# A change to a kernel

A Trainium2 kernel in raw Bass. Each change is traced through the code before it is run; then its result is given, and at the end why.

## The inputs

From the reference program:

~~~python
D_MODEL = 1024
BATCH = 1
SEQ = 512
DEPTH = 1
N_FOURIER_GROUPS = 4
FOURIER_GROUP_DIM = 128
FOURIER_WIDTH = N_FOURIER_GROUPS * FOURIER_GROUP_DIM
DIL_PATTERNS = ((128, 1), (512, 4), (2048, 16))
N_DIL_GROUPS = 3
HEADS_PER_DIL_GROUP = 4
DIL_HEAD_DIM = 64
DIL_HEADS = N_DIL_GROUPS * HEADS_PER_DIL_GROUP
DIL_WIDTH = DIL_HEADS * DIL_HEAD_DIM
DIL_OUT_WIDTH = HEADS_PER_DIL_GROUP * DIL_HEAD_DIM
MEM_LEN = 256
MEM_HEADS = 4
MEM_HEAD_DIM = 128
MEM_WIDTH = MEM_HEADS * MEM_HEAD_DIM
N_BRANCHES = 3
COL_A_END = FOURIER_WIDTH
COL_B_END = COL_A_END + 3 * DIL_WIDTH
COL_C_END = COL_B_END + MEM_WIDTH
COL_TOTAL = COL_C_END + N_BRANCHES * D_MODEL
REL_BUCKETS = 32
REL_MAX_DIST = 1024
PEER_HEADS = 8
PEER_KEYS = 128
PEER_EXPERTS = PEER_KEYS * PEER_KEYS
PEER_QUERY_DIM = 128
PEER_HALF = PEER_QUERY_DIM // 2
PEER_TOPK = 16
PEER_CHUNK = 128
ALPHA = (2.0 * DEPTH) ** 0.25
BETA = (8.0 * DEPTH) ** -0.25
LN_EPS = 1e-5
NEG_INF = -1e30
_drawn_inputs = setup_inputs
def setup_inputs(seed: int = 0) -> dict:
    key = jax.random.key(seed)
    ks = jax.random.split(key, 24)
    f32 = jnp.float32
    def nrm(k, shape, scale):
        return jax.random.normal(k, shape, f32) * scale
    return {
        "x": nrm(ks[0], (BATCH, SEQ, D_MODEL), 1.0),
        "mem": nrm(ks[1], (BATCH, MEM_LEN, D_MODEL), 1.0),
        "rel_bias": nrm(ks[2], (REL_BUCKETS, DIL_HEADS), 0.5),
        "ln0_g": 1.0 + nrm(ks[3], (D_MODEL,), 0.02),
        "ln0_b": nrm(ks[4], (D_MODEL,), 0.02),
        "w_in": nrm(ks[5], (DEPTH, D_MODEL, COL_TOTAL), D_MODEL ** -0.5),
        "b_in": nrm(ks[6], (DEPTH, COL_TOTAL), 0.02),
        "w_a": nrm(ks[7], (DEPTH, FOURIER_WIDTH, D_MODEL), FOURIER_WIDTH ** -0.5),
        "w_b": nrm(ks[8], (DEPTH, DIL_OUT_WIDTH, D_MODEL), DIL_OUT_WIDTH ** -0.5),
        "w_c": nrm(ks[9], (DEPTH, MEM_WIDTH, D_MODEL), MEM_WIDTH ** -0.5),
        "w_mem_kv": nrm(ks[10], (DEPTH, D_MODEL, 2 * MEM_WIDTH), D_MODEL ** -0.5),
        "w_o": nrm(ks[11], (DEPTH, D_MODEL, D_MODEL), BETA * D_MODEL ** -0.5),
        "ln1_g": 1.0 + nrm(ks[12], (DEPTH, D_MODEL), 0.02),
        "ln1_b": nrm(ks[13], (DEPTH, D_MODEL), 0.02),
        "w_pq": nrm(ks[14], (DEPTH, D_MODEL, PEER_HEADS * PEER_QUERY_DIM), D_MODEL ** -0.5),
        "sub_keys1": nrm(ks[15], (DEPTH, PEER_KEYS, PEER_HALF), PEER_HALF ** -0.5),
        "sub_keys2": nrm(ks[16], (DEPTH, PEER_KEYS, PEER_HALF), PEER_HALF ** -0.5),
        "u_tab": nrm(ks[17], (DEPTH, PEER_EXPERTS, D_MODEL), D_MODEL ** -0.5),
        "v_tab": nrm(ks[18], (DEPTH, PEER_EXPERTS, D_MODEL), BETA),
        "ln2_g": 1.0 + nrm(ks[19], (DEPTH, D_MODEL), 0.02),
        "ln2_b": nrm(ks[20], (DEPTH, D_MODEL), 0.02),
    }
def setup_inputs(seed=0):
    import zlib
    import numpy as np
    out = dict(_drawn_inputs(seed))
    spreads = {}
    factors = {'b_in': 3.191, 'ln2_g': 2.836, 'ln2_b': 2.949}
    for name, (base, spread) in spreads.items():
        noise = np.random.default_rng([zlib.crc32(name.encode()), seed]).standard_normal(out[name].shape)
        drawn = base * np.exp(spread * noise) if base else spread * noise
        out[name] = __import__('jax').numpy.asarray(drawn.astype(out[name].dtype))
    for name, factor in factors.items():
        out[name] = (out[name] * factor).astype(out[name].dtype)
    return out
~~~

## The kernel

This version passes the check below. Parts that the changes do not touch are left out, as marked.

~~~python
from contextlib import ExitStack
import math
import numpy as np
import concourse.bass as bass
from concourse import mybir
F32 = mybir.dt.float32
F32R = mybir.dt.float32r
F16 = mybir.dt.float16
U32 = mybir.dt.uint32
I32 = mybir.dt.int32
ALU = mybir.AluOpType
ACT = mybir.ActivationFunctionType
AX = mybir.AxisListType
P = 128
# ... lines 15 to 18 left out
GT = 2
GW = GT * P
DK = D // P
MEM = 256
CHUNK = 256
# ... lines 24 to 28 left out
HD = 64
# ... lines 30 to 35 left out
ALPHA = 2.0 ** 0.25
EPS = 1e-5
RSQRT_GUESS = float(0x5F3759DF)
HEADS = 8
TOPK = 16
KEYS = 128
# ... lines 42 to 44 left out
GATHER = (0, 1)
DENSE = (2, 3)
DN = len(DENSE) * HEADS
GN = len(GATHER) * HEADS
STEPS = DN + GN
ROWS = 5
TAB_RING = 3
KEY_ROWS = KEYS
CHUNKS = 2
CW = KEYS // CHUNKS
BT = 8
BATCHES = GW // BT
LAG = TOPK + 9
PAIRS_IN = GN * TOPK + LAG
TOP_AT = 6
GATE_UP = 2.0 ** 15
# ... lines 61 to 70 stand in the diff
SPLIT = list(QK) + list(QC)
PAIRS = TILES * DIL_HEADS
BRANCH_ORDER = [(2 * jj + i, b) for jj in range(DK // 2) for b in range(3) for i in range(2)]
BRANCH_AT = {key: n for n, key in enumerate(BRANCH_ORDER)}
SIGS = 4
# ... lines 76 to 83 left out
def x_pairs(c, b):
    return chunk_pairs(c) + X_PAIRS[c] * b // BATCHES
def v_pairs(c, i):
    return x_pairs(c, BATCHES) + V_PAIRS[c] * i // CW
class Units:
    def __init__(self):
        self.index, self.bank, self.reader, self.ordinal, self.before = {}, {}, {}, {}, {}
        self.emptied = {"act": 0, "dve": 0}
        self.owner = [None] * BANKS
        self.turn = 0
    def add(self, key, reader, bank=None, width=1):
        if bank is None:
            bank, self.turn = self.turn, (self.turn + 1) % BANKS
        self.before[key] = {self.owner[b] for b in range(bank, bank + width)} - {None}
        for b in range(bank, bank + width):
            self.owner[b] = key
        self.index[key], self.bank[key], self.reader[key] = len(self.index), bank, reader
        self.emptied[reader] += 1
        self.ordinal[key] = self.emptied[reader]
# ... lines 103 to 114 left out
def query_units(g):
# ... lines 116 to 120 left out
    return out + score_units(g, HEADS - 1)
def tail_units():
    first, second = gate_units(0), gate_units(1)
    return (first + out_units(0) + second[:EARLY_NEXT] + query_units(0) + second[EARLY_NEXT:] + out_units(1)
            + query_units(1))
def dense_units():
    out = []
    for e in range(CW):
# ... lines 129 to 136 stand in the diff
                out.append((("S", (c + 1) * CW + i), "act"))
    return out
def plan():
    u = Units()
# ... lines 141 to 172 left out
    for i in range(PAIRS + 1):
        if i + 1 < PAIRS:
            u.add(("S0", i + 1), "act", bank=2 * ((i + 1) % 2), width=2)
        if i == PAIRS:
            for n, (key, reader) in enumerate(tail[:EARLY_GATES]):
                u.add(key, reader, bank=n)
        if i >= 1:
            u.add(("O", i - 1), "dve", bank=6 + i % 2)
        if i < PAIRS:
            u.add(("T0", i), "act", bank=4)
            u.add(("T1", i), "dve", bank=5)
# ... lines 184 to 195 stand in the diff
def chunk_of(key):
    what, g = key[0:2]
    if what == "h1T":
        return None
# ... lines 200 to 206 left out
def chunk_plan():
# ... lines 208 to 217 left out
    for key, _ in tail_units():
# ... lines 219 to 223 left out
    for i, (key, last) in enumerate(c):
        slot = i % RING if i < late else (i - late) % LATE_RING
        loads[slot] = loads.get(slot, 0) + 1
        out.append((key, last, slot, held.get(slot), 16 * loads[slot]))
        held[slot] = last
    return out, late
def build(nc, x, mem, rel_bias, ln0_g, ln0_b, w_in, b_in, w_a, w_b, w_c, w_mem_kv, w_o,
          ln1_g, ln1_b, w_pq, sub_keys1, sub_keys2, u_tab, v_tab, ln2_g, ln2_b,
# ... lines 232 to 237 stand in the diff
    units, (chunks, late) = plan(), chunk_plan()
    chunk_at = {c[0]: c for c in chunks}
    ctx = ExitStack()
    with ctx:
        def sb(name, shape, dt=F32):
            return ctx.enter_context(nc.sbuf_tensor(name, shape, dt))
        def sem(name):
            return ctx.enter_context(nc.semaphore(name))
# ... lines 246 to 254 left out
        arena = sb("arena", [P, 186 * K])
        def at(kb, size):
            return arena[:, kb * K:(kb + size) * K]
# ... lines 258 to 264 left out
        part = at(84, 3).rearrange("p (b s) -> p b s", b=2)
        qT = at(61, 3).rearrange("p (b s) -> p b s", b=2)
        scores = [at(170, 16).rearrange("p (s k) -> p s k", s=GN), at(88, 16).rearrange("p (s k) -> p s k", s=DN)]
        u_ring = at(104, 4 * ROWS).rearrange("p (j d) -> p j d", j=ROWS)
        v_ring = at(124, 4 * ROWS).rearrange("p (j d) -> p j d", j=ROWS)
        ut_ring = at(144, 4 * TAB_RING).rearrange("p (j k e) -> p j k e", j=TAB_RING, k=DK)
        vt_ring = at(156, 4 * TAB_RING).rearrange("p (j d) -> p j d", j=TAB_RING)
        acts = at(40, 64).rearrange("p (e t) -> p e t", e=CW)
# ... lines 273 to 281 stand in the diff
        kT = at(138, 4).rearrange("p (t s) -> p t s", t=4)
        vm = at(142, 4).rearrange("p (m n) -> p m n", m=2)
        v_sb = at(94, 12).rearrange("p (r n) -> p r n", r=TILES)
        B0 = DIL_HEADS * TABLES * P
        bias = arena[:, 66 * K:66 * K + B0].rearrange("p (h j m) -> p h j m", h=DIL_HEADS, j=TABLES)
        prob = at(84, 8).rearrange("p (b k) -> p b k", b=2)
        probT = at(178, 8).rearrange("p (b j q) -> p b j q", b=2, j=8)
        zaT = at(66, 8).rearrange("p (g s) -> p g s", g=4)
# ... lines 290 to 298 left out
        h_back = u_ring[:, 0:GT, :]
# ... lines 300 to 303 left out
        early = sb("early", [P, 768 + 256 + 128 + 128 + 12])
# ... lines 305 to 319 left out
        iota_f, iota_u = sb("iota_f", [P, TOPK]), sb("iota_u", [P, TOPK], U32)
        iota_x = sb("iota_x", [P, KEYS, BT], F16)
        e12 = sb("e12", [P, 2, TOPK])
        keys_of = sb("keys_of", [P, 2, DN, TOPK])
        experts = sb("experts", [P, GN, TOPK], U32)
        neg_max = sb("neg_max", [P, STEPS])
        gate, gate_sum = sb("gate", [P, STEPS, TOPK]), sb("gate_sum", [P, STEPS])
# ... lines 327 to 336 stand in the diff
        gain_in, ln2_in = sem("gain_in"), sem("ln2_in")
        onehot_in, mask_in, chan_in, fourier_in = sem("onehot_in"), sem("mask_in"), sem("chan_in"), sem("fourier_in")
        beta_out, beta_copied, bias_in = sem("beta_out"), sem("beta_copied"), sem("bias_in")
        ring_in = [sem(f"ring_in{j}") for j in range(RING)]
        full = sem("psum_full")
        emptied = {"act": sem("act_emptied"), "dve": sem("dve_emptied")}
        consts = sem("consts")
        split_ready = sem("split_ready")
        h0_ready, h1_ready = sem("h0_ready"), sem("h1_ready")
        nm_ready, exp_ready, prob_ready = sem("nm_ready"), sem("exp_ready"), sem("prob_ready")
        dve_step = sem("dve_step")
        u_landed = [sem(f"u_landed{j}") for j in range(ROWS)]
        v_landed = [sem(f"v_landed{j}") for j in range(ROWS)]
        u_used, v_used = sem("u_used"), sem("v_used")
        ut_landed = [sem(f"ut_landed{j}") for j in range(TAB_RING)]
        vt_landed = [sem(f"vt_landed{j}") for j in range(TAB_RING)]
        vt_used = sem("vt_used")
# ... lines 354 to 361 stand in the diff
        def two_banks(key, lo, hi):
            b = units.bank[key]
            return ps[:, b:b + 2, :].rearrange("p a b -> p (a b)")[:, lo:hi]
        def wait_full(eng, key):
            eng.wait_ge(full, units.index[key] + 1)
        def wait_done(eng, key):
            eng.wait_ge(emptied[units.reader[key]], units.ordinal[key])
# ... lines 369 to 388 left out
        def _(sp):
            row = lambda a: a.rearrange("(a n) -> a n", a=1).broadcast_to([P, D])
            sp.dma_start(mem_sb, mem[0].rearrange("(m p) d -> p m d", p=P)).then_inc(mem_in, 16)
            def load(i):
                key, _, slot, before, _ = chunks[i]
                what, n = key[0:2]
                if before is not None:
                    wait_full(sp, before)
                dst = slot01[:, slot] if slot < 2 else slot23[:, slot - 2]
                cols = slice(n * CHUNK, (n + 1) * CHUNK)
# ... lines 399 to 402 left out
            for r in range(TILES):
                sp.dma_start(h[:, r, :], x_rows[r]).then_inc(x_in, 16)
            for i in range(1, 5):
                load(i)
            wait_full(sp, ("beta", 5))
            sp.dma_start(cos_t, c_cos.rearrange("(r p) s -> p r s", p=P)).then_inc(fourier_in, 16)
            sp.dma_start(sin_t, c_sin.rearrange("(r p) s -> p r s", p=P)).then_inc(fourier_in, 16)
            for i in range(5, 8):
                load(i)
            sp.wait_ge(beta_out, 16)
# ... lines 413 to 416 left out
            wait_full(sp, ("z", 2 * QK[-1] + 1))
            sp.wait_ge(beta_copied, 16)
# ... lines 419 to 424 left out
            wait_full(sp, ("Yo", 1, DK - 1, 2))
            def u_table(e):
                if e >= TAB_RING:
                    wait_full(sp, ("S", e - TAB_RING))
                sp.dma_start(ut_ring[:, e % TAB_RING], u_cols[e]).then_inc(ut_landed[e % TAB_RING], 16)
            def v_table(e):
                if e >= TAB_RING:
                    sp.wait_ge(vt_used, e - TAB_RING + 1)
                sp.dma_start(vt_ring[:, e % TAB_RING, :], v_tab[0, e * KEYS:(e + 1) * KEYS, :]
                             ).then_inc(vt_landed[e % TAB_RING], 16)
            for e in range(TAB_RING):
                u_table(e)
            sp.wait_ge(h1_ready, TILES)
            sp.dma_start(h_kept.rearrange("p (r d) -> p r d", r=GT), h[:, GT:TILES, :]).then_inc(h_out, 16)
# ... lines 439 to 452 stand in the diff
            for n, t in enumerate(GATHER):
                sp.wait_ge(out_ready, n + 1)
                sp.dma_start(out_rows[t], h[:, t, :]).then_inc(out_stored, 16)
            for n, t in enumerate(DENSE):
                sp.wait_ge(out_ready, GT + n + 1)
                sp.dma_start(out_rows[t], h_back[:, n, :]).then_inc(out_stored, 16)
            sp.wait_ge(out_stored, 16 * TILES)
        @block.gpsimd
        def _(pool):
# ... lines 462 to 464 left out
            nc.gpsimd.iota(iota_w, [[1, KEYS], [0, BT]], base=0, channel_multiplier=0).then_inc(consts, 1)
# ... lines 466 to 469 left out
            nc.gpsimd.tensor_copy(iota_x[:], iota_w).then_inc(consts, 1)
# ... lines 471 to 477 left out
            pool.dma_start(gains[:, 0, :], row(ln0_g).broadcast_to([P, D])).then_inc(gain_in, 16)
            pool.dma_start(gains[:, 1, :], row(ln0_b).broadcast_to([P, D])).then_inc(gain_in, 16)
            pool.dma_start(chan, c_chan).then_inc(chan_in, 16)
            v_lo = VV[0] * CHUNK
            pool.dma_start(v_bias, row(b_in[0, v_lo:v_lo + 768]).broadcast_to([P, 768])).then_inc(chan_in, 16)
# ... lines 483 to 485 left out
            pool.dma_start(gains[:, 0, :], row(ln1_g[0]).broadcast_to([P, D])).then_inc(gain_in, 16)
            pool.dma_start(gains[:, 1, :], row(ln1_b[0]).broadcast_to([P, D])).then_inc(gain_in, 16)
# ... lines 488 to 511 left out
        def _(pe):
# ... lines 513 to 519 left out
            def mm(dst, lhsT, rhs, start, stop):
                return nc.tensor.matmul(dst, lhsT, rhs, start=start, stop=stop, skip_group_check=True)
            def product(key, dst, pairs):
                begin(key)
                for n, (lhsT, rhs) in enumerate(pairs):
                    last = mm(dst, lhsT, rhs, n == 0, n == len(pairs) - 1)
                last.then_inc(full, 1)
            def transposes(key, srcs):
                begin(key)
                for n, src in enumerate(srcs):
                    last = nc.tensor.transpose(bank(key, n * P, (n + 1) * P), src, ident[:])
                last.then_inc(full, 1)
# ... lines 532 to 570 left out
            for r in range(TILES):
                for gg in range(2):
                    key = ("PQ", r, gg)
                    begin(key)
                    for g in range(2):
                        last = mm(bank(key, g * 256, (g + 1) * 256), zaT[:, 2 * gg + g, r * P:(r + 1) * P], chan,
                                  True, True)
                    last.then_inc(full, 1)
            wait_done(pe, ("PQ", TILES - 1, 1))
            pe.wait_ge(fourier_in, 32)
            for g in range(4):
                key = ("Y", g)
                begin(key)
                for lo, table, part_of in ((0, cos_t, pq[:, :, g, 0:P]), (EVEN, sin_t, pq[:, :, g, P:2 * P])):
                    for r in range(TILES):
                        last = mm(bank(key, lo, lo + table.shape[2]), part_of[:, r, :], table[:, r, :],
                                  r == 0, r == TILES - 1)
                last.then_inc(full, 1)
            def project_split(n):
                pe.wait_ge(split_ready, 2 * (1 + SPLIT.index(n // 2) + 1))
                high, _, low = split_chunk(n // 2)
                cols = slice((n % 2) * P, (n % 2 + 1) * P)
# ... lines 593 to 600 left out
            def raw_scores(i):
# ... lines 602 to 604 left out
                rows = slice(HD * (hd % 2), HD * (hd % 2) + HD)
                toks = slice(r * P, (r + 1) * P)
                mm(two_banks(key, 768, 1024), zT[:, 12 + hd, toks], kT[:, hd, :], True, True)
                mm(two_banks(key, 0, 512), zT[rows, hd // 2, toks], zT[rows, 6 + hd // 2, :], True, True)
                for g in (1, 2):
                    last = mm(two_banks(key, 384 + 128 * g, 512 + 128 * g), zT[rows, 2 * g + hd // 2, toks],
                              zT[rows, 6 + 2 * g + hd // 2, toks], True, True)
                last.then_inc(full, 1)
            def attended(i):
# ... lines 614 to 622 left out
                for m in range(2):
                    last = mm(bank(key, P, 2 * P), vm[:, m, hd * P:(hd + 1) * P], probT[:, i % 2, 6 + m, :],
                              m == 0, m == 1)
                last.then_inc(full, 1)
            def tail_unit(key):
# ... lines 628 to 657 left out
                elif what == "SC":
# ... lines 659 to 661 left out
                    for i, tile in enumerate(score_tiles(g)[half]):
                        r = tile - GROUPS[g][0]
                        last = mm(bank(key, i * 2 * KEYS, (i + 1) * 2 * KEYS), query(g, n)[:, r * P:(r + 1) * P],
                                  KK[:], True, True)
                    last.then_inc(full, 1)
# ... lines 667 to 693 left out
            wait_done(pe, ("O", PAIRS - 1))
            for key, _ in tail[EARLY_GATES:]:
                tail_unit(key)
            def table_dots(e):
# ... lines 698 to 716 stand in the diff
                        last = mm(y_ps[:, r, half * 512:(half + 1) * 512],
                                  acts[:, e % CW, r * P:(r + 1) * P],
                                  vt_ring[:, e % TAB_RING, half * 512:(half + 1) * 512], e == 0, e == KEYS - 1)
                last.then_inc(vt_used, 1)
            for e in range(CW):
                table_dots(e)
# ... lines 723 to 734 stand in the diff
                        table_dots((c + 1) * CW + i)
        @block.scalar
        def _(sca):
            done = emptied["act"]
            def take(key, dst, src, func=ACT.Copy, **kw):
                wait_full(sca, key)
                nc.scalar.activation(dst, src, func, **kw).then_inc(done, 1)
# ... lines 742 to 750 left out
            wait_done(sca, ("bT",))
            wait_done(sca, ("beta", 5))
# ... lines 753 to 760 left out
            def exps(i):
                sca.wait_ge(nm_ready, i + 1)
                if i >= 2:
                    wait_full(sca, ("T1", i - 2))
# ... lines 765 to 767 left out
                nc.scalar.activation(prob[:, i % 2, 768:1024], two_banks(key, 768, 1024), ACT.Exp, scale=SCALE_C,
                                     bias=nm[:, i % 2, 1:2], accum_out=sums[:, i % 2, 1:2]).then_inc(done, 1)
            exps(0)
            for i in range(PAIRS):
                if i + 1 < PAIRS:
                    exps(i + 1)
                if i >= 2:
                    wait_full(sca, ("O", i - 2))
                take(("T0", i), probT[:, i % 2, 0:4, :], quads(bank(("T0", i))))
            def tail_unit(key):
                what, g = key[0:2]
                if what == "G":
                    j, b = key[2:]
                    at_n = BRANCH_AT[j, b]
                    if at_n >= SIGS or g >= 1:
                        wait_done(sca, ("Yo", g - (at_n < SIGS)) + BRANCH_ORDER[at_n - SIGS])
# ... lines 784 to 788 left out
                elif what == "Q":
                    n = key[2]
                    if n >= 2:
                        wait_full(sca, score_units(g, n - 2)[-1][0])
                    elif g >= 1:
                        wait_full(sca, score_units(g - 1, HEADS - 2 + n)[-1][0])
# ... lines 795 to 802 left out
            def gates_of(s):
                sca.wait_ge(best_ready, s + 1)
                nc.scalar.activation(gate[:, s, :], best[:, s, :], ACT.Exp, bias=neg_max[:, s:s + 1],
                                     accum_out=gate_sum[:, s:s + 1]).then_inc(gate_ready, 1)
            def activate(s):
                sca.wait_ge(u_used, (s + 1) * TOPK)
                nc.scalar.activation(act[:, s % 2, :], dots[:, s % 2, :], ACT.Gelu).then_inc(act_ready, 1)
            def after_pairs(lo, hi):
                for p in range(lo, hi):
                    s, k = divmod(p, TOPK)
                    if k == TOPK - 1 and s < GN:
                        activate(s)
                    if k == TOP_AT and s + 2 < GN:
                        gates_of(s + 2)
            def table_acts(e):
# ... lines 818 to 823 stand in the diff
                    tail_unit(key)
                elif key[1] == 1:
                    if n == FIRST_TOPS:
                        for s in range(2):
                            gates_of(s)
                    if n >= FIRST_TOPS + 2:
                        after_pairs(tail_pairs(n - 3), tail_pairs(n - 2))
                    n += 1
            after_pairs(tail_pairs(n - 3), TAIL_PAIRS)
            top_pairs = lambda e: TAIL_PAIRS + min(TOP_PAIRS, e * TOP_PAIRS // 36)
            rest_pairs = lambda e: top_pairs(CW) + REST_PAIRS * max(0, e - 34) // (CW - 34)
            for e in range(CW):
                if e == EXP_AT:
                    sca.wait_ge(logits_ready, 1)
                    nc.scalar.activation(gate[:, GN:STEPS, :], gate[:, GN:STEPS, :], ACT.Exp).then_inc(exps_ready, 1)
                table_acts(e)
# ... lines 840 to 853 stand in the diff
            class Chain:
                def __init__(self, base):
                    self.base, self.n = base, 0
                def value(self):
                    return self.base + self.n
                def add(self, *ins):
                    for x in ins:
                        x.then_inc(dve_step, 1)
                        self.n += 1
                def wait(self):
                    dve.wait_ge(dve_step, self.value())
                def link(self, *ins):
                    self.add(*ins)
                    self.wait()
# ... lines 868 to 902 left out
            nc.vector.tensor_copy(KK[HD:P, P:2 * P], bank(("KK",), 0, P)[HD:P]).then_inc(done, 1)
            dve.wait_ge(mask_in, 16)
            for b in range(6):
# ... lines 906 to 908 left out
                nc.vector.scalar_tensor_tensor(out=beta[:, lo:hi], in0=bank(key, 0, hi - lo)[0:DIL_HEADS],
                                               scalar=1.0 / SCALE_B, in1=mask[:, lo:hi], op0=ALU.mult,
                                               op1=ALU.add).then_inc(done, 1)
            def split(x, high, low):
                c.link(nc.vector.tensor_copy(high, x))
                nc.vector.tensor_tensor(low, x, high.bitcast(F32), ALU.subtract).then_inc(split_ready, 1)
            def split_weights(n):
# ... lines 916 to 919 left out
                high, whole, low = split_chunk(n)
                for i in range(2):
                    rows = slice(4 * i, 4 * i + 4)
# ... lines 923 to 926 left out
            for r in range(TILES):
                for gg in range(2):
                    key = ("PQ", r, gg)
                    wait_full(dve, key)
                    nc.vector.tensor_copy(pq[:, r, 2 * gg:2 * gg + 2, :], bank(key).rearrange("p (g c) -> p g c", g=2)
                                          ).then_inc(done, 1)
            dve.wait_ge(beta_out, 16)
            half = P // 2
            for g in range(4):
# ... lines 936 to 945 left out
                nc.vector.tensor_copy(tile_of(0)[:, 0:P:half], bank(key, ODD, EVEN)).then_inc(done, 1)
# ... lines 947 to 968 left out
            def normalise(i):
# ... lines 970 to 974 left out
                nc.vector.tensor_scalar(prob[:, i % 2, 768:1024], prob[:, i % 2, 768:1024], rinv[:, i % 2, 1:2],
                                        None, ALU.mult).then_inc(prob_ready, 1)
            def take_attended(i):
# ... lines 978 to 980 left out
                rows = slice(HD * (hd % 2), HD * (hd % 2) + HD)
                nc.vector.tensor_copy(attended_of(r)[rows, 4 + hd // 2, :], bank(key, 0, P)[rows])
                nc.vector.tensor_copy(attended_of(r)[:, 6 + hd, :], bank(key, P, 2 * P)).then_inc(done, 1)
# ... lines 984 to 986 left out
            for b in range(3):
                for r in range(TILES):
                    key = ("v", b, r)
                    wait_full(dve, key)
                    nc.vector.tensor_tensor(v_sb[:, r, b * CHUNK:(b + 1) * CHUNK], bank(key, 0, CHUNK),
                                            v_bias[:, b * CHUNK:(b + 1) * CHUNK], ALU.add).then_inc(done, 1)
                if b == 0:
                    normalise(0)
            for i in range(PAIRS + 1):
# ... lines 996 to 1001 left out
                if i < PAIRS:
# ... lines 1003 to 1005 left out
                    nc.vector.tensor_copy(probT[:, i % 2, 4:8, :], quads(bank(("T1", i)))).then_inc(done, 1)
            def tail_unit(key):
                what, g = key[0:2]
                wait_full(dve, key)
                if what == "Yo":
# ... lines 1011 to 1013 left out
                    into, gated = merged[:, j, 0:m], part[:, n % 2, 0:m]
                    if b == 0:
                        nc.vector.tensor_tensor(into, sig[:, n % SIGS, 0:m], bank(key, 0, m), ALU.mult
                                                ).then_inc(done, 1)
                    else:
                        c.link(nc.vector.tensor_tensor(gated, sig[:, n % SIGS, 0:m], bank(key, 0, m), ALU.mult))
                        wait_done(dve, ("Yo", g, j, b - 1))
                        nc.vector.tensor_tensor(into, into, gated, ALU.add).then_inc(done, 1)
                elif what == "WO":
                    n, r = key[2:]
                    tile = GROUPS[g][r]
                    cols = slice(n * CHUNK, (n + 1) * CHUNK)
                    nc.vector.scalar_tensor_tensor(out=h[:, tile, cols], in0=h[:, tile, cols], scalar=ALPHA,
                                                   in1=bank(key, 0, CHUNK), op0=ALU.mult, op1=ALU.add
                                                   ).then_inc(done, 1)
                elif what == "ET":
                    r = key[1]
                    cols = slice(r * P, (r + 1) * P)
# ... lines 1032 to 1039 stand in the diff
                layer_norm(h_tile, list(GROUPS[g]), c, gain_in, 64, h1_ready)
            def top_halves(s):
                if s < GN:
                    wait_done(dve, ("SC", s // HEADS, s % HEADS, s // HEADS))
                else:
                    wait_done(dve, ("SC", 1, s % HEADS, 0))
                half = lambda t, x: t[:, x * KEYS:(x + 1) * KEYS]
                for r in range(2):
                    lo, hi = 8 * r, 8 * r + 8
                    src = score_of(s) if r == 0 else s12b
                    c.link(*[nc.vector.max(v12[:, x, lo:hi], half(src, x)) for x in range(2)])
                    c.add(*[nc.vector.max_index(i12[:, x, lo:hi], v12[:, x, lo:hi], half(src, x)) for x in range(2)])
                    if r == 0:
                        c.add(*[nc.vector.match_replace(half(s12b, x), v12[:, x, lo:hi], half(src, x), LOWEST)
                                for x in range(2)])
                    c.wait()
            def top_pairs(s):
                c.link(nc.vector.tensor_tensor(cand, v12[:, 0, :].unsqueeze(2).broadcast_to([P, TOPK, TOPK]),
                                               v12[:, 1, :].unsqueeze(1).broadcast_to([P, TOPK, TOPK]), ALU.add))
                flat = lambda t: t.rearrange("p a b -> p (a b)")
                for r in range(2):
                    lo, hi = 8 * r, 8 * r + 8
                    src = flat(cand if r == 0 else candb)
                    c.link(nc.vector.max(best[:, s, lo:hi], src))
                    c.add(nc.vector.max_index(pos[:, lo:hi], best[:, s, lo:hi], src))
                    if r == 0:
                        c.add(nc.vector.match_replace(flat(candb), best[:, s, lo:hi], src, LOWEST))
                    c.wait()
                if s < GN:
                    nc.vector.tensor_scalar(neg_max[:, s:s + 1], best[:, s, 0:1], -1.0, None, ALU.mult
                                            ).then_inc(best_ready, 1)
                c.link(nc.vector.tensor_scalar(ab[:, 0, :], pos[:], 4, None, ALU.logical_shift_right),
                       nc.vector.tensor_scalar(ab[:, 1, :], pos[:], TOPK - 1, None, ALU.bitwise_and))
                c.link(nc.vector.tensor_tensor(
                    pick.rearrange("p x k a -> p (x k) a"),
                    ab[:].rearrange("p x k -> p (x k)").unsqueeze(2).broadcast_to([P, 2 * TOPK, TOPK]),
                    iota_f[:].unsqueeze(1).broadcast_to([P, 2 * TOPK, TOPK]), ALU.is_equal))
                c.link(nc.vector.tensor_tensor(
                    pick, pick, i12[:].unsqueeze(2).broadcast_to([P, 2, TOPK, TOPK]), ALU.mult))
                if s >= GN:
                    c.add(nc.vector.tensor_reduce(keys_of[:, :, s - GN, :], pick, AX.X, ALU.add))
                else:
                    c.link(nc.vector.tensor_reduce(e12[:], pick, AX.X, ALU.add))
                    nc.vector.scalar_tensor_tensor(out=experts[:, s, :], in0=e12[:, 0, :], scalar=float(KEYS),
                                                   in1=e12[:, 1, :], op0=ALU.mult, op1=ALU.add
                                                   ).then_inc(expert_ready, 1)
            def logits():
                mine = slice(GN, STEPS)
                c.wait()
                nc.vector.tensor_tensor(gate[:, mine, :], best[:, mine, :],
                                        best[:, mine, 0:1].broadcast_to([P, DN, TOPK]), ALU.subtract
                                        ).then_inc(logits_ready, 1)
            def shares():
                mine = slice(GN, STEPS)
                dve.wait_ge(exps_ready, 1)
                c.link(nc.vector.tensor_reduce(gate_sum[:, mine], gate[:, mine, :], AX.X, ALU.add))
                c.link(nc.vector.reciprocal(gate_inv[:, mine], gate_sum[:, mine]))
# ... lines 1097 to 1119 stand in the diff
                    dve.wait_ge(act_ready, s - 1)
                dve.wait_ge(u_landed[n % ROWS], landed_at(n))
                row = u_ring[:, n % ROWS, :]
                nc.vector.tensor_tensor_reduce(row, row, h[:, GATHER[s // HEADS], :], 1.0, 0.0, ALU.mult, ALU.add,
                                               dots[:, s % 2, k:k + 1]).then_inc(u_used, 1)
# ... lines 1125 to 1131 left out
            def weigh(s, k):
# ... lines 1133 to 1136 left out
                if n % (HEADS * TOPK) == 0:
                    nc.vector.tensor_scalar(y_acc, row, by, None, ALU.mult).then_inc(v_used, 1)
# ... lines 1139 to 1142 left out
            def gathered_norm(i):
                t = GATHER[i]
                dve.wait_ge(v_used, (i + 1) * HEADS * TOPK)
# ... lines 1146 to 1149 left out
            def pairs(lo, hi):
                for p in range(lo, hi):
                    s, k = divmod(p, TOPK)
                    if s < GN:
                        dot(s, k)
                    n = p - LAG
                    if n == 0:
                        wait_full(dve, ("SC", 0, HEADS - 1, 0))
                    if n >= 0:
# ... lines 1159 to 1179 stand in the diff
            first_norm(0)
            for n, key in enumerate([key for key in dve_tail if key[1] == 1]):
                tail_unit(key)
                if FIRST_TOPS - 4 < n <= FIRST_TOPS:
                    half = n - (FIRST_TOPS - 3)
                    (top_pairs if half % 2 else top_halves)(half // 2)
                pairs(tail_pairs(n - 1) if n else 0, tail_pairs(n))
            first_norm(1)
            for i in range(DN):
                top_halves(GN + i)
                top_pairs(GN + i)
                pairs(TAIL_PAIRS + TOP_PAIRS * i // DN, TAIL_PAIRS + TOP_PAIRS * (i + 1) // DN)
            logits()
            at = TAIL_PAIRS + TOP_PAIRS
            pairs(at, chunk_pairs(0))
# ... lines 1195 to 1214 stand in the diff
    n = np.abs(rel)
    nf = np.maximum(n, 1).astype(np.float32)
    large = exact + (np.log(nf / exact) / np.float32(math.log(1024 / exact)) * (half - exact)).astype(np.int32)
    return np.where(rel > 0, half, 0) + np.where(n < exact, n, np.minimum(large, half - 1))
# ... lines 1219 to 1265 left out
~~~

## The check

Each version is built for the chip and then run in the instruction-level simulator with its race detector on. The run must end, and the outputs must be finite and agree with the reference within bounds. A version can fail by a data race, a semaphore race, a deadlock, NaN or inf, wrong values, a read of memory that it has not written, or a refusal by the build. The simulator fills memory that was never written with NaN and refuses most reads of bytes that still belong to an earlier tile.

## Change 1, to the kernel above

~~~diff
--- before.py
+++ after.py
@@ -61,10 +61,14 @@
 ACT_LAG = 2
 YO_PAIRS, TAIL_PAIRS = 36, 40
 TOP_PAIRS = 8
-REST_PAIRS = 42
-X_PAIRS = (4, 4)
-V_PAIRS = (118, PAIRS_IN - TAIL_PAIRS - TOP_PAIRS - REST_PAIRS - sum(X_PAIRS) - 118)
+REST_PAIRS = 34
+X_PAIRS = (4, 0)
+V_PAIRS = (108, PAIRS_IN - TAIL_PAIRS - TOP_PAIRS - REST_PAIRS - sum(X_PAIRS) - 108)
+KEPT = 2 * BT
+GRP = 8
+GATED_LAG = 4
 FIRST_TOPS = 6
+TOP_PAIR = {TOPK * (s - 2) + TOP_AT if s != HEADS - 1 else TOPK * (s - 2) - 4: s for s in range(2, GN)}
 YO_UNITS = 24
 HELD, EXP_AT = 48, 40
 ZA, QK, VV, QC, GA = range(0, 2), range(2, 8), range(8, 11), range(11, 13), range(13, 25)
@@ -129,8 +133,8 @@
         out.append((("S", e), "act"))
         if e == CW - 4:
             out += [(("ET", r), "dve") for r in range(GT)]
+    out += [(("X", b), "dve") for b in range(BATCHES)]
     for c in range(CHUNKS):
-        out += [(("X", c, b), "dve") for b in range(BATCHES)]
         for i in range(CW):
             out.append((("V", c * CW + i), None))
             if c + 1 < CHUNKS:
@@ -184,12 +188,11 @@
     u.turn = EARLY_GATES
     for key, reader in tail[EARLY_GATES:]:
         u.add(key, reader)
-    u.before["y"] = {u.owner[b] for b in range(2, 6)} - {None}
     for key, reader in dense_units():
         if key[0] == "S":
             u.add(key, reader, bank=key[1] % 2)
         elif key[0] == "X":
-            u.add(key, reader, bank=6 + key[2] % 2)
+            u.add(key, reader, bank=2 + 2 * (key[1] % 3), width=2)
         elif key[0] == "ET":
             u.add(key, reader, bank=6 + key[1])
     return u
@@ -232,6 +235,7 @@
           c_onehot, c_mask, c_chan, c_cos, c_sin, u_cols, out):
     beta_dram = nc.dram_tensor("beta_rows", [DIL_HEADS * TABLES, DELTAS], F32).ap()
     beta_copies = nc.dram_tensor("beta_copies", [DIL_HEADS * TABLES, P, DELTAS], F32).ap()
+    gates_kept = nc.dram_tensor("gates_kept", [GW // KEPT, P, CW, KEPT], F32).ap()
     h_kept = nc.dram_tensor("h_kept", [P, GT * D], F32).ap()
     tile_rows = lambda t: t[0].rearrange("(m r) d -> r m d", r=TILES)
     x_rows, out_rows = tile_rows(x), tile_rows(out)
@@ -273,9 +277,10 @@
         y_acc = hT[:, :, 0:P]
         onehots = arena[:, 8 * K:16 * K].bitcast(F16)
         hot2 = onehots[:, 0:2 * BT * KEYS].rearrange("p (b e t) -> p b e t", b=2, t=BT)
-        hot1 = onehots[:, 2 * BT * KEYS:2 * BT * KEYS + BT * CW].rearrange("p (e t) -> p e t", t=BT)
-        hot_at = 2 * BT * KEYS + BT * CW
-        hotg_0 = onehots[:, hot_at:hot_at + 2 * BT * CW].rearrange("p (i e t) -> p i e t", i=2, t=BT)
+        hotg = [t.rearrange("p (i e t) -> p i e t", i=2, t=BT)
+                for t in (onehots[:, 2 * BT * KEYS:4 * BT * KEYS], vt_ring[:, TAB_RING - 1, :].bitcast(F16))]
+        kept = at(170, 8).rearrange("p (j e t) -> p j e t", j=2, t=KEPT)
+        gates_back = [t.rearrange("p (q e t) -> p q e t", e=GRP, t=KEPT) for t in (at(8, 8), at(170, 8))]
         slot23 = at(162, 16).rearrange("p (s k n) -> p s k n", s=2, k=DK)
         o_1 = at(146, 15).rearrange("p (k s) -> p k s", k=10)
         zT = at(106, 32).rearrange("p (t s) -> p t s", t=16)
@@ -327,10 +332,11 @@
         gate_inv = sb("gate_inv", [P, STEPS])
         dots, act, coef = sb("dots", [P, 2, TOPK]), sb("act", [P, 2, TOPK]), sb("coef", [P, 2, TOPK])
         keyT = sb("keyT", [P, 2, GW], F16)
-        gateT = at(168, 2).bitcast(F16)[:, 0:2 * GW].rearrange("p (i t) -> p i t", i=2)
+        gateT = at(168, 2).bitcast(F16)[:, 0:GW]
         scaled = early[:, 256:512].rearrange("p (i t) -> p i t", i=2)
-        hotg_1 = sb("hotg_1", [P, 2, CW, BT], F16)
-        hotg = [hotg_0, hotg_1[:]]
+        hot1_0 = sb("hot1_0", [P, KEYS, BT], F16)
+        hot1 = [hot1_0[:], early[:, 768:1280].bitcast(F16).rearrange("p (e t) -> p e t", t=BT)]
+        low = at(168, 2)[:, GW:2 * GW]
         ps = ctx.enter_context(nc.psum_tensor("ps", [P, BANKS, 512], F32))
         y_ps = ps[:, 2:6, :].rearrange("p (r a) b -> p r (a b)", r=GT)
         x_in, mem_in, small_in = sem("x_in"), sem("mem_in"), sem("small_in")
@@ -354,8 +360,11 @@
         expert_ready, best_ready, gate_ready = sem("expert_ready"), sem("best_ready"), sem("gate_ready")
         logits_ready, exps_ready = sem("logits_ready"), sem("exps_ready")
         shares_ready, hot_ready = sem("shares_ready"), sem("hot_ready")
+        hot1_ready, low_ready = sem("hot1_ready"), sem("low_ready")
         act_ready = sem("act_ready")
-        h_out, h_in = sem("h_out"), sem("h_in")
+        spilled, gates_out = sem("spilled"), [sem(f"gates_out{j}") for j in range(2)]
+        gates_landed, regated = [sem(f"gates_landed{j}") for j in range(2)], sem("regated")
+        h_out, h_in, h_scaled = sem("h_out"), sem("h_in"), sem("h_scaled")
         out_ready, out_stored = sem("out_ready"), sem("out_stored")
         def bank(key, lo=0, hi=512):
             return ps[:, units.bank[key], lo:hi]
@@ -439,14 +448,31 @@
             sp.dma_start(gains[:, 0, :], row(ln2_g[0])).then_inc(ln2_in, 16)
             sp.dma_start(gains[:, 1, :], row(ln2_b[0])).then_inc(ln2_in, 16)
             wait_full(sp, ("Q", 1, HEADS - 1))
-            for e in range(TAB_RING):
+            for e in range(TAB_RING - 1):
                 v_table(e)
             for e in range(TAB_RING, CW + TAB_RING):
                 u_table(e)
+            for q in range(GW // KEPT):
+                sp.wait_ge(spilled, (q + 1) * KEPT // BT)
+                sp.dma_start(gates_kept[q], kept[:, q % 2]).then_inc(gates_out[q % 2], 16)
+            wait_full(sp, ("X", BATCHES - 1))
+            v_table(TAB_RING - 1)
+            def gates_in(j):
+                if j >= 2:
+                    sp.wait_ge(regated, j - 1)
+                sp.dma_start(gates_back[j % 2].rearrange("p q e t -> p q (e t)"),
+                             gates_kept[:, :, j * GRP:(j + 1) * GRP, :].rearrange("q p e t -> p q (e t)")
+                             ).then_inc(gates_landed[j % 2], 16)
+            for j in range(2):
+                sp.wait_ge(gates_out[j], 16 * (GW // KEPT // 2))
             for e in range(TAB_RING, KEYS):
                 v_table(e)
                 if CW + e < KEYS:
                     u_table(CW + e)
+                if e < 2 + TAB_RING:
+                    gates_in(e - TAB_RING)
+                elif e % GRP == GRP - 1 and 2 * GRP < e < CW + 2:
+                    gates_in(e // GRP)
             sp.wait_ge(u_used, GN * TOPK)
             sp.wait_ge(h_out, 16)
             sp.dma_start(h_back, h_kept.rearrange("p (r d) -> p r d", r=GT)).then_inc(h_in, 16)
@@ -698,19 +724,24 @@
                 key = ("S", e)
                 pe.wait_ge(ut_landed[e % TAB_RING], 16 * (e // TAB_RING + 1))
                 product(key, bank(key, 0, GW), [(ut_ring[:, e % TAB_RING, k, :], hT[:, k, GW:2 * GW]) for k in range(DK)])
-            def scatter(c, b):
-                key = ("X", c, b)
-                n = c * BATCHES + b
-                pe.wait_ge(hot_ready, n + 1)
+            def scatter(b):
+                key = ("X", b)
+                pe.wait_ge(hot_ready, b + 1)
+                pe.wait_ge(low_ready, b + 1)
                 begin(key)
+                if b >= 3:
+                    pe.wait_ge(spilled, b - 2)
                 for t in range(BT):
+                    into = ps[:, units.bank[key] + t // 4, t % 4:4 * KEYS:4]
                     for i in range(2):
-                        last = mm(bank(key)[:, t:BT * CW:BT], hot2[:, n % 2, :, t], hotg[n % 2][:, i, :, t],
-                                  i == 0, i == 1)
+                        last = mm(into, hot2[:, b % 2, :, t], hotg[b % 2][:, i, :, t], i == 0, i == 1)
                 last.then_inc(full, 1)
             def table_sums(e):
-                if e % CW == 0:
-                    wait_done(pe, ("X", e // CW, BATCHES - 1))
+                if e == 0:
+                    wait_done(pe, ("X", BATCHES - 1))
+                    pe.wait_ge(spilled, BATCHES)
+                if e >= CW and e % GRP == 0:
+                    pe.wait_ge(regated, (e - CW) // GRP + 1)
                 pe.wait_ge(vt_landed[e % TAB_RING], 16 * (e // TAB_RING + 1))
                 for r in range(GT):
                     for half in range(2):
@@ -723,12 +754,9 @@
                 if e == CW - 4:
                     for r in range(GT):
                         tail_unit(("ET", r))
+            for b in range(BATCHES):
+                scatter(b)
             for c in range(CHUNKS):
-                for b in range(BATCHES):
-                    scatter(c, b)
-                if c == 0:
-                    for key in sorted(units.before["y"], key=lambda k: units.index[k]):
-                        wait_done(pe, key)
                 for i in range(CW):
                     table_sums(c * CW + i)
                     if c + 1 < CHUNKS:
@@ -818,6 +846,23 @@
                 if e >= CW:
                     sca.wait_ge(vt_used, e - CW + 1)
                 take(("S", e), acts[:, e % CW, :], bank(("S", e), 0, GW), ACT.Gelu)
+            def low_parts(b):
+                if b >= 2:
+                    wait_full(sca, ("X", b - 2))
+                sca.wait_ge(hot1_ready, b + 1)
+                for t in range(BT):
+                    last = nc.scalar.activation(hotg[b % 2][:, 1, :, t], hot1[b % 2][:, :, t], ACT.Copy,
+                                                scale=low[:, b * BT + t:b * BT + t + 1])
+                last.then_inc(low_ready, 1)
+            def spill(b):
+                key, (q, i) = ("X", b), divmod(b, KEPT // BT)
+                wait_done(sca, key)
+                if q >= 2:
+                    sca.wait_ge(gates_out[q % 2], 16 * (q // 2))
+                bk = units.bank[key]
+                nc.scalar.activation(kept[:, q % 2, :, i * BT:(i + 1) * BT].rearrange("p e (k t) -> p k e t", k=2),
+                                     ps[:, bk:bk + 2, 4 * CW:8 * CW].rearrange("p k (e t) -> p k e t", t=4),
+                                     ACT.Copy).then_inc(spilled, 1)
             tail, n = tail_units(), 0
             for key, reader in tail:
                 if reader == "act":
@@ -840,14 +885,20 @@
                 after_pairs(top_pairs(e), top_pairs(e + 1))
                 after_pairs(rest_pairs(e), rest_pairs(e + 1))
             after_pairs(rest_pairs(CW), chunk_pairs(0))
+            low_parts(0)
+            for b in range(BATCHES):
+                if b + 1 < BATCHES:
+                    low_parts(b + 1)
+                spill(b)
+                after_pairs(x_pairs(0, b), x_pairs(0, b + 1))
             for c in range(CHUNKS):
-                for b in range(BATCHES):
-                    after_pairs(x_pairs(c, b), x_pairs(c, b + 1))
                 for i in range(CW):
                     if c + 1 < CHUNKS:
                         table_acts((c + 1) * CW + i)
                     after_pairs(v_pairs(c, max(0, i - ACT_LAG)), v_pairs(c, max(0, i + 1 - ACT_LAG)))
                 after_pairs(v_pairs(c, CW - ACT_LAG), v_pairs(c, CW))
+            sca.wait_ge(h_in, 16)
+            nc.scalar.activation(h_back, h_back, ACT.Copy, scale=ALPHA).then_inc(h_scaled, 1)
         @block.vector
         def _(dve):
             done = emptied["dve"]
@@ -1032,8 +1083,8 @@
                     for x in range(2):
                         nc.vector.tensor_copy(keyT[:, x, cols], bank(key, x * P, (x + 1) * P))
                     c.link(nc.vector.tensor_scalar(scaled[:, r, :], bank(key, 2 * P, 3 * P), GATE_UP, None, ALU.mult))
-                    c.link(nc.vector.tensor_copy(gateT[:, 0, cols], scaled[:, r, :]))
-                    nc.vector.tensor_tensor(gateT[:, 1, cols], scaled[:, r, :], gateT[:, 0, cols], ALU.subtract
+                    c.link(nc.vector.tensor_copy(gateT[:, cols], scaled[:, r, :]))
+                    nc.vector.tensor_tensor(low[:, cols], scaled[:, r, :], gateT[:, cols], ALU.subtract
                                             ).then_inc(done, 1)
             def first_norm(g):
                 wait_done(dve, ("WO", g, 3, len(GROUPS[g]) - 1))
@@ -1097,23 +1148,20 @@
                 nc.vector.tensor_tensor(gate[:, mine, :], gate[:, mine, :],
                                         gate_inv[:, mine].unsqueeze(2).broadcast_to([P, DN, TOPK]), ALU.mult
                                         ).then_inc(shares_ready, 1)
-            def one_hots(k, b):
-                n = k * BATCHES + b
-                if n >= 2:
-                    wait_full(dve, ("X", (n - 2) // BATCHES, (n - 2) % BATCHES))
-                elif n == 0:
+            def one_hots(b):
+                if b >= 2:
+                    wait_full(dve, ("X", b - 2))
+                elif b == 0:
                     wait_done(dve, ("ET", GT - 1))
                     dve.wait_ge(h_out, 16)
-                if n >= 1:
-                    dve.wait_ge(hot_ready, n)
+                if b >= 2:
+                    dve.wait_ge(low_ready, b - 1)
                 toks = slice(b * BT, (b + 1) * BT)
-                rows = slice(k * CW, (k + 1) * CW)
-                wide = lambda t, m: t[:, toks].unsqueeze(1).broadcast_to([P, m, BT])
-                c.link(nc.vector.tensor_tensor(hot1, iota_x[:, rows, :], wide(keyT[:, 0, :], CW), ALU.is_equal))
-                nc.vector.tensor_tensor(hot2[:, n % 2], iota_x[:], wide(keyT[:, 1, :], KEYS), ALU.is_equal)
-                nc.vector.tensor_tensor(
-                    hotg[n % 2], hot1.unsqueeze(1).broadcast_to([P, 2, CW, BT]),
-                    gateT[:, :, toks].unsqueeze(2).broadcast_to([P, 2, CW, BT]), ALU.mult).then_inc(hot_ready, 1)
+                wide = lambda t: t[:, toks].unsqueeze(1).broadcast_to([P, KEYS, BT])
+                nc.vector.tensor_tensor(hot1[b % 2], iota_x[:], wide(keyT[:, 0, :]), ALU.is_equal).then_inc(hot1_ready, 1)
+                nc.vector.tensor_tensor(hot2[:, b % 2], iota_x[:], wide(keyT[:, 1, :]), ALU.is_equal)
+                dve.wait_ge(hot1_ready, b + 1)
+                nc.vector.tensor_tensor(hotg[b % 2][:, 0], hot1[b % 2], wide(gateT), ALU.mult).then_inc(hot_ready, 1)
             def dot(s, k):
                 n = s * TOPK + k
                 if k == 0 and s >= 2:
@@ -1159,21 +1207,25 @@
                         if n % TOPK == 0:
                             coefficient(n // TOPK)
                         weigh(*divmod(n, TOPK))
-                    if s + 2 < GN:
-                        if k == TOP_AT:
-                            top_halves(s + 2)
-                            top_pairs(s + 2)
+                    if p in TOP_PAIR:
+                        top_halves(TOP_PAIR[p])
+                        top_pairs(TOP_PAIR[p])
                     if n + 1 == HEADS * TOPK:
                         gathered_norm(0)
-            def take_spread(k, b):
-                key = ("X", k, b)
+            def take_spread(b):
+                key = ("X", b)
                 wait_full(dve, key)
                 if b == 0:
-                    wait_done(dve, ("S", k * CW + CW - 1))
-                mine = acts[:, :, b * BT:(b + 1) * BT]
-                nc.vector.scalar_tensor_tensor(out=mine, in0=bank(key).rearrange("p (e t) -> p e t", t=BT),
-                                               scalar=1.0 / GATE_UP, in1=mine, op0=ALU.mult, op1=ALU.mult
-                                        ).then_inc(done, 1)
+                    wait_done(dve, ("S", CW - 1))
+                mine = acts[:, :, b * BT:(b + 1) * BT].rearrange("p e (k t) -> p k e t", k=2)
+                bk = units.bank[key]
+                nc.vector.tensor_tensor(mine, ps[:, bk:bk + 2, 0:4 * CW].rearrange("p k (e t) -> p k e t", t=4),
+                                        mine, ALU.mult).then_inc(done, 1)
+            def regate(j):
+                wait_done(dve, ("S", CW + (j + 1) * GRP - 1))
+                dve.wait_ge(gates_landed[j % 2], 16 * (j // 2 + 1))
+                mine = acts[:, j * GRP:(j + 1) * GRP, :].rearrange("p e (q t) -> p q e t", t=KEPT)
+                nc.vector.tensor_tensor(mine, mine, gates_back[j % 2], ALU.mult).then_inc(regated, 1)
             dve_tail = [key for key, reader in tail_units() if reader == "dve"]
             for key in [key for key in dve_tail if key[1] == 0]:
                 tail_unit(key)
@@ -1195,20 +1247,24 @@
             shares()
             for r in range(GT):
                 tail_unit(("ET", r))
-            for k in range(CHUNKS):
-                one_hots(k, 0)
-                for b in range(BATCHES):
-                    if b + 1 < BATCHES:
-                        one_hots(k, b + 1)
-                    take_spread(k, b)
-                    pairs(x_pairs(k, b), x_pairs(k, b + 1))
-                pairs(v_pairs(k, 0), v_pairs(k, CW))
+            one_hots(0)
+            for b in range(BATCHES):
+                if b + 1 < BATCHES:
+                    one_hots(b + 1)
+                take_spread(b)
+                pairs(x_pairs(0, b), x_pairs(0, b + 1))
+            for i in range(CW + GATED_LAG):
+                if i < CW:
+                    pairs(v_pairs(0, i), v_pairs(0, i + 1))
+                if i >= GRP - 1 + GATED_LAG and (i - GATED_LAG) % GRP == GRP - 1:
+                    regate((i - GATED_LAG) // GRP)
+            pairs(v_pairs(1, 0), v_pairs(1, CW))
             gathered_norm(1)
             dve.wait_ge(vt_used, KEYS)
-            dve.wait_ge(h_in, 16)
+            dve.wait_ge(h_scaled, 1)
             for r in range(GT):
-                c.link(nc.vector.scalar_tensor_tensor(out=h_back[:, r, :], in0=h_back[:, r, :], scalar=ALPHA,
-                                                      in1=y_ps[:, r, :], op0=ALU.mult, op1=ALU.add))
+                c.link(nc.vector.scalar_tensor_tensor(out=h_back[:, r, :], in0=y_ps[:, r, :], scalar=1.0 / GATE_UP,
+                                                      in1=h_back[:, r, :], op0=ALU.mult, op1=ALU.add))
             layer_norm(lambda r: h_back[:, r - GT, :], list(DENSE), c, ln2_in, 32, out_ready)
 def t5_bucket(rel):
     half, exact = BUCKETS // 2, BUCKETS // 4
~~~

### Trace

1. Hunks in order.
   - Constants: `REST_PAIRS` 34, `X_PAIRS` (4,0), `V_PAIRS` (108, rest), `KEPT` 16, `GRP` 8, `GATED_LAG` 4, and the `TOP_PAIR` map.
   - `dense_units`: one set of 32 X units, each for all 128 keys.
   - `plan`: X takes two banks at 2, 4 or 6; `before["y"]` goes.
   - DRAM `gates_kept`.
   - Arena: `hotg` at 12..16 KB and in the last `vt_ring` slot; `kept` at 170..178; `gates_back` at 8..16 and 170..178.
   - `gateT` halves, `low` is fp32, `hot1` has two buffers (`hot1_0`, `early`).
   - Nine more semaphores.
   - SP: stores and reloads of gates. PE: `scatter`, `table_sums`. ACT: `low_parts`, `spill`, h scaling. DVE: `one_hots`, `take_spread`, `regate`, tail arithmetic.

2. Do the sizes fit?
   - `onehots` is 8 KB, 4096 halves. `hot2` takes 0:2048 and `hotg[0]` 2048:4096, where 2·8·128 = 2048.
   - A `vt_ring` slot of 1024 floats is 2048 halves, which is [2,128,8].
   - `early[:, 768:1280]` is 1024 halves, inside 1292 floats.
   - `kept` is 2·64·16 = 2048 floats. `gates_back` is 2048 = 16·8·16.
   - `at(168,2)` holds `gateT` in floats 0:128 and `low` in 256:512, disjoint.
   - `hot1_0` adds 2048 bytes and `hotg_1` gives 2048 back. No growth.

3. Pair counts. `PAIRS_IN` = 256+25 = 281, so the second `V_PAIRS` is 281−40−8−34−4−108 = 87. X covers pairs 82..85, V0 86..193, V1 194..280. `chunk_pairs` is left out; these figures take it as the running sum. ACT ends its first loop at `rest_pairs(64)` = 48+34 = 82, matching DVE.

4. `kept` overlays score slots 0..7 (1 KB each from 170). Are any still to be read? Slot s is read by `top_halves(s)` at pair 16(s−2)+6. Slot 6 is at 70, slot 7 would be at 86, after X begins. `TOP_PAIR` moves s=7 to 80−4 = 76, below 82. Slot 8 starts at 178, outside `kept`. `spill(0)` waits for X0 to be emptied by DVE, which comes after pair 76 and its `c.wait()`. Order of tops is 70, 76, 102, so `best_ready` still rises in s order. ACT's `gates_of(7)` at pair 86 only finds it earlier.

5. PSUM. `X0` begins on banks 2-3, X1 on 4-5, X2 on 6-7 (after both ET), X3 on 2-3 again. X3 has two readers of X0: DVE through `begin` (its body is left out; its use of `before` is taken as for width-2 S0), ACT through `pe.wait_ge(spilled, b - 2)` = 1. For b=31 the wait is 29, covering X28. Can DVE and ACT read one bank together? `spill` opens with `wait_done(sca, key)`, so ACT follows DVE. The y banks 2..5: `table_sums(0)` waits for X31 emptied and `spilled` 32, and X0/X1 inherited the tail owners, so the removed "y" waits are covered.

6. Matmul output. `t % 4:4 * KEYS:4` gives 128 columns in bank t//4, one bank each. The start matmul of t=1 clears the bank's written-bits, but t=0's pair is already complete; the i=1 matmul follows its own i=0, whose columns are set. Reads use `(e t)` with t=4 and k as bank: token k·4+t, key e. Columns 0:256 are keys 0..63, 256:512 are 64..127. Right.

7. One-hot buffers. At b=2 DVE waits X0 full (hot2, hotg free, own read of hot1 done) and `low_ready` 1 (ACT finished hot1[0]). At b=31 it waits X29 and 30. The RAW on `hot1` has `dve.wait_ge(hot1_ready, b + 1)`. ACT writes `hotg[...][:, 1]` after X(b−2) full; DVE writes `[:, 0]`, other bytes. ACT reads `low`, written before ET's done, and `hot1_ready` 1 is issued after `wait_done(dve, ("ET", GT - 1))`. The `h_out` wait guards 8..16 KB before either writer.

8. Is `early[768:1280]` dead by then? Its other views are in left-out lines. `v_bias` and `chan` are plainly early uses; no tops run in X. No printed conflict.

9. The borrowed `vt_ring` slot: only slots 0 and 1 are loaded first; `v_table(2)` comes after `wait_full(sp, ("X", BATCHES - 1))`. `u_table` up to 66 waits only S63. `PE` needs slot 2 at `table_sums(2)`, later.

10. Cycle in X? ACT: low0, low1, spill0, low2, spill1, low3. X3 needs low_ready 4 and spilled 1; spill1 needs only X1. DVE's one_hots(b+1) needs X(b−1) and low_ready b, both earlier. `spill(4)` (q=2) waits gates_out[0] ≥ 16, from store q=0, whose wait is spilled 2. No cycle. Each gates_out semaphore has one DMA in flight, since store q+2 follows spills gated by store q.

11. Reload. Both gates_out reach 128 before `gates_in(0)`, so DRAM and region 170..178 are settled; 8..16 is free by X31 full. Calls: e=3→0, e=4→1, then 23,31,…,63→2..7. `gates_in(2)` waits regated 1. Could SP starve that? `regate(0)` runs at DVE i=11 and needs S71, whose table was issued at e=7. DVE reaches pair 105, `coefficient(5)`, needing activation 5 at ACT pair 95, reached at ACT i=7 after S71. By e=23 all are supplied. Last: `gates_in(7)` at e=63; regate(7) at i=67, the loop's last value. PE e=120 wants 8. ACT never waits on `regated`.

12. `regate` writes slots 8j..8j+7 after S(64+8j+7) emptied, itself after `vt_used`, so PE's earlier reads are over. PE reads them only after `regated`. Shapes are both p q e t.

13. Arithmetic. Both chunks now keep the 2^15 factor; the end multiplies `y_ps` by `1.0 / GATE_UP` and adds h_back, which ACT scaled by `ALPHA` after `h_in`. DVE waits `h_scaled`. h_in itself follows `u_used` 256, so the ring rows are idle. An ACTIVATE takes a [P,1] pointer scale, so `scale=low[...]` is legal; PSUM is only read by ACT and DVE, with one PSUM input each.

14. Weighing: no fault was found. The riskiest new access is `spill` writing `kept` over score slots, closed by `TOP_PAIR` placing s=7 at pair 76 ahead of 82; next is `hot1[1]` in `early`, whose other views are unseen. The forecast is a pass.

Verdict before the run: it passes the check (chance of passing: 86 in 100).

### Result

The version passed the check.

## Why change 1 passed

A near version failed with a data race:

~~~text
RaceCondition: Single-core race (core 0)
READ(arena) without proper synchronization with prior op WRITE(arena) which is Activation instruction #549, but this READ is only synchronized with Activation instructions through #548.
Prior Instruction I-8879 : ACT Activation wait:S[gates_out1]>=112 out=[dt.float32@arena_set+44544:[[47616, 128], [4, 2], [16, 64], [1, 4]]] in=[dt.float32@ps_set+1280:[[4096, 128], [512, 2], [1, 256]], 0, 1, 0] func=ActivationFunctionType.Copy  update:S[spilled]++1
Current Instruction I-11514 : DVE Max wait:S[act_emptied]>=119 out=[dt.float32@v12_set:[[32, 128], [1, 8]]] in=[dt.float32@arena_set+45312:[[47616, 128], [1, 128]]]  update:S[dve_step]++1
~~~

From that version to this one:

~~~diff
--- before.py
+++ after.py
@@ -69,4 +69,5 @@
 GATED_LAG = 4
 FIRST_TOPS = 6
+TOP_PAIR = {TOPK * (s - 2) + TOP_AT if s != HEADS - 1 else TOPK * (s - 2) - 4: s for s in range(2, GN)}
 YO_UNITS = 24
 HELD, EXP_AT = 48, 40
@@ -1207,8 +1208,7 @@
                             coefficient(n // TOPK)
                         weigh(*divmod(n, TOPK))
-                    if s + 2 < GN:
-                        if k == TOP_AT:
-                            top_halves(s + 2)
-                            top_pairs(s + 2)
+                    if p in TOP_PAIR:
+                        top_halves(TOP_PAIR[p])
+                        top_pairs(TOP_PAIR[p])
                     if n + 1 == HEADS * TOPK:
                         gathered_norm(0)
~~~

`kept` sits at 170 to 178 KB, over score slots 0 to 7, so every read of those slots must come before the gate stores. `TOP_PAIR` keeps it right: slot 7 would fall at pair 16·5+6 = 86, and the map moves it to 80−4 = 76. The X block covers pairs 82 to 85, and `spill(0)` starts only after DVE has emptied X0, later in DVE's order than pair 76 and its `c.wait()`.

The near version keeps `if k == TOP_AT`, so `top_halves(7)` runs at pair 86, after X. The message shows that pair. The writer waits for `gates_out1` at 112 = 16·7, so q = 15, and its output starts at float 44544, the start of `kept[:, 1]`, so i = 0, which is `spill(30)`. It writes `kept[:, 1]` from float 44544. The DVE Max reads float 45312, and (45312−43520)/256 = 7, the first half of score slot 7. Its `act_emptied` wait covers the score copy, not the spill.

The deciding rule comes from the message: a read must be synchronized with the last writer of its bytes. A wait alone would still have returned gates in place of scores, since earlier spills to `kept[:, 1]` had already overwritten them (outcome on a chip not run). Slot 8 begins at 178 KB, outside `kept`, so its top at pair 102 is safe.

The trace in hindsight. Step 4 decided it: it found the overlay of `kept` on score slots 0 to 7, computed 86 for the unmoved slot 7, and closed it with pair 76 before 82. This is exactly the near version's fault. Step 3 assumed the left-out `chunk_pairs`, step 5 assumed what `begin` waits for, and step 8 left the other views of `early` open. The pass settles, for the simulator, that `hot1[1]` in `early` meets no live data, that PSUM banks 2 to 7 are handed over in order, and that the `regated` reload does not starve the loader.

To carry over. When a new buffer is laid over per-step slots, compute the loop position of the last read of each covered slot and compare it with the first new write, above all where the change also moves the loop boundaries.
